# A change to a kernel

A Trainium2 kernel in raw Bass. Each change is traced through the code before it is run; then its result is given, and at the end why.

## The inputs

From the reference program:

~~~python
D_MODEL = 1024
BATCH = 1
SEQ = 512
DEPTH = 1
GRID_W = 64
CTX_LEN = 256
N_HEADS = 8
QK_NOPE_DIM = 64
QK_ROPE_DIM = 32
V_HEAD_DIM = 64
Q_LORA_RANK = 384
KV_LORA_RANK = 256
ROPE_THETA = 10000.0
CONV_DIM = 512
CONV_WIDTH = 3
D_FF = 2816
Q_BLOCK = 128
EPS = 1e-6
ATTN_DIM = N_HEADS * V_HEAD_DIM
KV_END = KV_LORA_RANK
KR_END = KV_END + QK_ROPE_DIM
Q_END = KR_END + Q_LORA_RANK
CX_END = Q_END + CONV_DIM
CB_END = CX_END + CONV_DIM
CC_END = CB_END + CONV_DIM
GA_END = CC_END + D_MODEL
GC_END = GA_END + D_MODEL
IN_COLS = GC_END
kernel_name = 'hybrid_mla_shortconv_convffn_dit_block'
_drawn_inputs = setup_inputs
def setup_inputs(seed: int = 0) -> dict:
    key = jax.random.key(seed)
    ks = jax.random.split(key, 24)
    L, D = DEPTH, D_MODEL
    def nrm(k, shape, fan_in, gain=1.0):
        return jax.random.normal(k, shape, jnp.float32) * (gain * fan_in ** -0.5)
    def norm_gain(k, shape):
        return 1.0 + 0.05 * jax.random.normal(k, shape, jnp.float32)
    def bias(k, shape):
        return 0.02 * jax.random.normal(k, shape, jnp.float32)
    return {
        'x': jax.random.normal(ks[0], (BATCH, SEQ, D), jnp.float32),
        'c': jax.random.normal(ks[1], (BATCH, D), jnp.float32),
        'ctx': jax.random.normal(ks[2], (BATCH, CTX_LEN, D), jnp.float32),
        'c_ctx': jax.random.normal(ks[3], (D,), jnp.float32),
        'w_ada': nrm(ks[4], (L, D, 6 * D), D, 0.5),
        'b_ada': bias(ks[5], (L, 6 * D)),
        'norm1_g': norm_gain(ks[6], (L, D)),
        'w_in': nrm(ks[7], (L, D, IN_COLS), D),
        'q_norm_g': norm_gain(ks[8], (L, Q_LORA_RANK)),
        'kv_norm_g': norm_gain(ks[9], (L, KV_LORA_RANK)),
        'w_uq': nrm(ks[10], (L, Q_LORA_RANK, N_HEADS * (QK_NOPE_DIM + QK_ROPE_DIM)), Q_LORA_RANK),
        'w_ukv': nrm(ks[11], (L, KV_LORA_RANK, N_HEADS * (QK_NOPE_DIM + V_HEAD_DIM)), KV_LORA_RANK),
        'conv_w': nrm(ks[12], (L, CONV_WIDTH, CONV_DIM), CONV_WIDTH),
        'conv_b': bias(ks[13], (L, CONV_DIM)),
        'w_attn_out': nrm(ks[14], (L, ATTN_DIM, D), ATTN_DIM),
        'w_conv_out': nrm(ks[15], (L, CONV_DIM, D), CONV_DIM),
        'w_o': nrm(ks[16], (L, D, D), D),
        'norm2_g': norm_gain(ks[17], (L, D)),
        'w_up': nrm(ks[18], (L, D, 2 * D_FF), D),
        'ffn_conv_w': nrm(ks[19], (L, CONV_WIDTH, 2 * D_FF), CONV_WIDTH),
        'ffn_conv_b': bias(ks[20], (L, 2 * D_FF)),
        'w_down': nrm(ks[21], (L, D_FF, D), D_FF),
        'final_g': norm_gain(ks[22], (D,)),
    }
def setup_inputs(seed=0):
    import zlib
    import numpy as np
    out = dict(_drawn_inputs(seed))
    spreads = {}
    factors = {'ctx': 8.0,
     'c_ctx': 4.159,
     'norm1_g': 3.045,
     'q_norm_g': 8.0,
     'kv_norm_g': 8.0,
     'w_uq': 4.16,
     'conv_b': 26.147,
     'norm2_g': 3.579,
     'ffn_conv_b': 8.0}
    for name, (base, spread) in spreads.items():
        noise = np.random.default_rng([zlib.crc32(name.encode()), seed]).standard_normal(out[name].shape)
        drawn = base * np.exp(spread * noise) if base else spread * noise
        out[name] = __import__('jax').numpy.asarray(drawn.astype(out[name].dtype))
    for name, factor in factors.items():
        out[name] = (out[name] * factor).astype(out[name].dtype)
    return out
~~~

## The kernel

This version passes the check below. Parts that the changes do not touch are left out, as marked.

~~~python
from contextlib import ExitStack
import numpy as np
import concourse.bass as bass
from concourse import mybir
F32 = mybir.dt.float32
F32R = mybir.dt.float32r
ACT = mybir.ActivationFunctionType
ALU = mybir.AluOpType
AX = mybir.AxisListType
P = 128
D = 1024
T = 512
C = 256
K = T + C
GRID_W = 64
HEADS = 8
NOPE, ROPE, VDIM = 64, 32, 64
QK = NOPE + ROPE
QR, KVR = 384, 256
CONV = 512
FF = 2816
# ... lines 22 to 30 left out
DT = D // P
QT, KVT, CT, FT = QR // P, KVR // P, CONV // P, FF // P
TT, CTT, KT = T // P, C // P, K // P
SCALE = float(QK) ** -0.5
HALVES = ((0, T // 2), (T // 2, T))
SLOTS = 4
RAW = 2
UNIT = 1024
BANK = 512
R_C, R_CC, R_BADA, R_N1, R_N2, R_FG = 0, 8, 16, 64, 72, 80
# ... lines 41 to 43 left out
R_CW = R_CB + CT
R_END0 = R_CW + 3 * CT
R_FW = P
R_FB = R_FW + 6 * FT
R_END = R_FB + 2 * FT
U_ADA = 0
U_KR = U_ADA + 2 * DT
U_UQ = (U_KR + 2, U_KR + 3, U_KR + 5, U_KR + 6)
# ... lines 52 to 56 left out
U_O = U_MERGE + 3 * DT
U_UP = U_O + DT
# ... lines 59 to 65 stand in the diff
    (j, n, at, size) for j in range(1, CT) for n, size in ((0, 8), (1, 8), (2, 6)) for at in range(0, 3 * DT, size))
# ... lines 67 to 73 stand in the diff
          rope_tab, out):
    stack = ExitStack()
    with stack:
        def sem(name):
            return stack.enter_context(nc.semaphore(name))
        def sb(name, shape, dt=F32, scope=stack):
            return scope.enter_context(nc.sbuf_tensor(name, shape, dt))
        raw = sb("raw", [P, RAW, UNIT])
        whi = sb("whi", [P, SLOTS, UNIT], F32R)
        wlo = sb("wlo", [P, SLOTS, UNIT], F32R)
        hhi = sb("hhi", [P, DT, T], F32R)
        hlo = sb("hlo", [P, DT, T], F32R)
        work = sb("work", [P, 6, T])
        tab = sb("tab", [P, T])
        ident = sb("ident", [P, P])
        ones = sb("ones", [P, P])
        eps = sb("eps", [P, 1])
        prm = sb("prm", [P, R_END])
        mod = sb("mod", [P, 6 * DT])
        shift = sb("shift", [P, 2, DT])
        gain0 = sb("gain0", [P, DT])
        gain = sb("gain", [P, 3, DT])
        cvec = sb("cvec", [P, DT, 2])
        sel = sb("sel", [4, 2])
        small = sb("small", [P, 32])
        early = ExitStack()
        xt = sb("xt", [P, TT, D], scope=early)
        lkhi = sb("lkhi", [P, DT, KVR], F32R, scope=early)
        lklo = sb("lklo", [P, DT, KVR], F32R, scope=early)
# ... lines 103 to 116 stand in the diff
        qlo = sb("qlo", [P, HEADS, T], F32R, scope=att)
        cq = ExitStack()
        cqhi = sb("cqhi", [P, QT, T], F32R, scope=cq)
        cqlo = sb("cqlo", [P, QT, T], F32R, scope=cq)
        krot = sb("krot", [P, K], scope=cq)
        krot2 = sb("krot2", [P, T], scope=cq)
        qtmp = sb("qtmp", [P, T], scope=cq)
# ... lines 124 to 127 left out
        ckhi = sb("ckhi", [P, KVT, K], F32R, scope=att)
# ... lines 129 to 133 left out
        ckraw = sb("ckraw", [P, KVT, K], scope=pr)
# ... lines 135 to 164 left out
        ps = stack.enter_context(nc.psum_tensor("ps", [P, 8, BANK], F32))
        def wide(bank):
            return ps[:, bank:bank + 2, :].rearrange("p b n -> p (b n)")[:, 0:K]
# ... lines 168 to 179 left out
        ada_loaded = [sem(f"ada_loaded{s}") for s in range(SLOTS)]
        win_loaded = [sem(f"win_loaded{s}") for s in range(RAW)]
        w_hi, w_lo, w_used = sem("w_hi"), sem("w_lo"), sem("w_used")
        S = {}
        def s(name):
            if name not in S:
                S[name] = sem(name)
            return S[name]
        def wait(e, semaphore, value):
            if not (isinstance(value, int) and value <= 0):
                e.wait_ge(semaphore, value)
# ... lines 191 to 208 left out
        def column_tile(slot, w, c0, kt=DT):
# ... lines 210 to 245 left out
        def split_hi(act, u, slot):
            arrived(act, u, slot)
            wait(act, w_used, u - SLOTS + 1)
            rv, hv, _ = views(u, slot)
            for n, (r, h) in enumerate(zip(rv, hv)):
                ins = nc.scalar.activation(h, r, ACT.Copy)
            ins.then_inc(w_hi, 1)
# ... lines 253 to 258 left out
        def used(e, u):
            e.wait_ge(w_used, u + 1)
        def query_ready(e, h):
            if h % 2 == 0:
                e.wait_ge(s("q_ps"), h // 2 + 1)
            else:
                used(e, U_UQ[h // 2])
        flat = work[:].rearrange("p a n -> p (a n)")
        sqk = [flat[:, m * K:(m + 1) * K] for m in range(2)]
        def qval(h):
            return (work[:, 3, :], qtmp[:])[h % 2]
        def probs(g):
            if g % 3 < 2:
                return prob[:, g % 3, :]
            return flat[:, 2 * T:2 * T + K]
        kraw = flat[:, 2 * T + K:2 * T + 2 * K]
        def neg_max(g):
            return small[:, 14 + g % 4:15 + g % 4]
# ... lines 277 to 280 left out
        k_rms, k_inv = small[:, 8:8 + KT], small[:, 18:18 + KT]
        q_rms = small[:, 4:4 + TT]
        q_scale = small[:, 26:26 + TT]
        def neg_bias(g):
            return small[:, g % 4:g % 4 + 1]
        conv_y = tab[:]
        def conv_x(j):
            return work[:, 1, :] if j else cx0[:]
        def conv_unit(j, n):
# ... lines 290 to 296 stand in the diff
        def tile_of(t, slot, k, n=P):
            return t[:, slot, k * n:(k + 1) * n]
        def mm3(pe, o, l, r, start, stop):
            pe.matmul(o, l[0], r[0], start=start, stop=False)
            pe.matmul(o, l[0], r[1], start=False, stop=False)
            return pe.matmul(o, l[1], r[0], start=False, stop=stop)
        def project(pe, o, slot, hi, lo, kt=DT, k0=0, start=True, stop=True):
            for k in range(kt):
                last = mm3(pe, o, (tile_of(whi, slot, k0 + k), tile_of(wlo, slot, k0 + k)),
                           (hi[:, k, :], lo[:, k, :]), start and k == 0, stop and k == kt - 1)
            return last
# ... lines 308 to 316 left out
        def _(sp):
            def rows_to(g, r0, a, n):
                sp.dma_start(G[r0:r0 + n, g, :], a).then_inc(s("prm_loaded" if g == 0 else "prm_ffn_loaded"), 16)
            fw = ffn_conv_w.rearrange("k (r n) -> (k r) n", n=P)
            small_loads = [
# ... lines 322 to 332 left out
            for n, v in enumerate((c.rearrange("a (r n) -> (a r) n", n=P), c_ctx.rearrange("(r n) -> r n", n=P))):
                sp.dma_start(G[n * DT:(n + 1) * DT, 3, :], v).then_inc(s("c_loaded"), 16)
            def token_load(t):
# ... lines 336 to 367 stand in the diff
                kr = raw[:, u % RAW, 0:DT // 2 * QK].rearrange("p (k n) -> p k n", n=QK)
                load(sp, u, u % SLOTS, [(kr[:, k:k + 2, :], rows_of(w_in, 4 * n + k, 4 * n + k + 2, KR_END - QK, QK)) for k in (0, 2)])
            def query_load(m):
                slot = U_UQ[m] % SLOTS
                view = raw[:, slot % RAW, 0:2 * QT * QK].rearrange("p (k h n) -> p k h n", k=QT, n=QK)
# ... lines 373 to 519 left out
        def _(act):
# ... lines 521 to 529 left out
            def upper_copy(t):
                act.wait_ge(s("xT_ps"), t + 1)
                nc.scalar.activation(xnT[:, 4:8, t * P:(t + 1) * P], ps[:, UPPER_BANK[t], :]
                                     .rearrange("p (k n) -> p k n", n=P), ACT.Copy).then_inc(s("xT_act"), 1)
            def token_rms(t):
                act.wait_ge(s(f"x_loaded{t}"), 16)
                wait(act, s("x_ssq"), t)
                nc.scalar.activation(flat[:, T:T + D], xt[:, t % TT, :], ACT.Square,
                                     accum_out=small[:, t:t + 1]).then_inc(s("x_ssq"), 1)
                act.wait_ge(s("x_ssq"), t + 1)
                nc.scalar.activation(small[:, 8 + t:9 + t], small[:, t:t + 1], ACT.Sqrt, bias=eps[:, 0:1],
# ... lines 541 to 553 stand in the diff
            def stream_hi(n):
                k, lo, hi, to, _, g = stream(n)
                act.wait_ge(s("mods1"), 2 * k + 2)
                act.wait_ge(s("xT_dve" if k < 4 else "xT_act"), TT if n < DT else KT)
# ... lines 558 to 592 stand in the diff
                nc.scalar.activation(kraw[:, lo:hi], ps[:, 6, 0:hi - lo], ACT.Copy).then_inc(s("k_raw"), 1)
            def keys_raw(pair):
                act.wait_ge(s("k_ps"), 2 * pair + 2)
# ... lines 596 to 619 stand in the diff
                nc.scalar.activation(conv_x(j), ps[:, 7, :], ACT.Copy).then_inc(s("c_x"), 1)
            def conv_mid(j):
                act.wait_ge(s("c_prod"), j + 1)
                wait(act, s("z_lo"), j)
                nc.scalar.activation(conv_y, conv_x(j), ACT.Identity, bias=prm[:, R_CB + j:R_CB + j + 1],
                                     scale=prm[:, R_CW + CT + j:R_CW + CT + j + 1]).then_inc(s("c_mid"), 1)
            def conv_hi(j):
                act.wait_ge(s("c_z"), j + 1)
                act.wait_ge(s("s_ps"), TT * (2 * j + 2))
                nc.scalar.activation(qhi[:, 2 * j + 1, :], conv_y, ACT.Copy).then_inc(s("z_hi"), 1)
# ... lines 630 to 647 stand in the diff
                    first_keys_raw(kt - 2)
                if kt == 3:
                    act.wait_ge(s("k_raw"), 2)
                    nc.scalar.activation(khi[0:NOPE, 0, :], kraw[0:NOPE, :], ACT.Copy).then_inc(s("k_hi"), 1)
                if kt == 4:
# ... lines 653 to 791 left out
            for d in Y_ACT:
                act.wait_ge(s("x3_rinv"), 1)
                act.wait_ge(s("y_ps"), d + 1)
                for t in range(TT):
                    nc.scalar.activation(yo[:, t, d * P:(d + 1) * P], ps[:, d, t * P:(t + 1) * P], ACT.Copy,
                                         scale=small[:, 4 + t:5 + t]).then_inc(s("y_act"), 1)
        @block.vector
        def _(dve):
            dve.wait_ge(s("chl_hi"), 1)
            nc.vector.tensor_tensor(out=chl[:, :, 2:4], in0=cvec[:], in1=chl[:, :, 0:2].bitcast(F32), op=ALU.subtract).then_inc(s("chl_lo"), 1)
            nc.vector.tensor_tensor(out=sel[:], in0=ident[0:4, 0:2], in1=ident[0:4, 2:4], op=ALU.add).then_inc(s("sel"), 1)
            def lower_copy(t):
                dve.wait_ge(s("xT_ps"), t + 1)
                nc.vector.tensor_copy(xnT[:, 0:4, t * P:(t + 1) * P], ps[:, LOWER_BANK[t], :]
                                      .rearrange("p (k n) -> p k n", n=P)).then_inc(s("xT_dve"), 1)
            def token_norm(t):
                dve.wait_ge(s("x_rms"), t + 1)
                nc.vector.reciprocal(small[:, 24 + t:25 + t], small[:, 8 + t:9 + t]).then_inc(s("x_rinv"), 1)
                dve.wait_ge(s("x_rinv"), t + 1)
# ... lines 811 to 822 stand in the diff
                dve.wait_ge(s("xT_dve" if k < 4 else "xT_act"), TT if n < DT else KT)
                nc.vector.tensor_scalar(ht[:, n % 2, 0:hi - lo], xnT[:, k, lo:hi], gain[:, g, k:k + 1],
                                        shift[:, g, k:k + 1], ALU.mult, ALU.add).then_inc(s("h_t"), 1)
            def stream_lo(n):
                k, lo, hi, src, dst, _ = stream(n)
                dve.wait_ge(s("h_t"), n + 1)
                dve.wait_ge(s("h_hi"), n + 1)
# ... lines 830 to 841 stand in the diff
            dve.wait_ge(s("prm"), 1)
# ... lines 843 to 873 stand in the diff
            for m in range(QT):
                dve.wait_ge(s("cq_hi"), m + 1)
                nc.vector.scalar_tensor_tensor(out=cqlo[:, m, :], in0=ps[:, m, :], scalar=prm[:, R_QG + m:R_QG + m + 1],
                                               in1=cqhi[:, m, :].bitcast(F32), op0=ALU.mult, op1=ALU.subtract).then_inc(s("cq_lo"), 1)
                if m >= 1:
# ... lines 879 to 900 stand in the diff
                dve.wait_ge(s("kr"), 5 + 2 * b)
                nc.vector.tensor_tensor(out=klo[NOPE:QK, b, :], in0=kr, in1=khi[NOPE:QK, b, :].bitcast(F32),
                                        op=ALU.subtract).then_inc(s("kr"), 1)
            def value_lo(kt):
                dve.wait_ge(s("v_hi"), kt + 1)
                nc.vector.tensor_tensor(out=vs[:, kt, :, VDIM:], in0=ps[:, VALUE_BANK[kt], :].rearrange("p (h n) -> p h n", n=VDIM),
                                        in1=vs[:, kt, :, 0:VDIM].bitcast(F32), op=ALU.subtract).then_inc(s("v_lo"), 1)
            def keys_lo(h):
                dve.wait_ge(s("k_hi"), h + 1)
# ... lines 910 to 931 stand in the diff
            def conv_product(j):
                used(dve, conv_unit(j, 1))
                dve.wait_ge(s("c_x"), j + 1)
                nc.vector.tensor_tensor(out=conv_x(j), in0=ps[:, 7, :], in1=conv_x(j), op=ALU.mult).then_inc(s("c_prod"), 1)
# ... lines 936 to 1120 left out
        def _(pe):
# ... lines 1122 to 1125 left out
            def unit(u):
                pe.wait_ge(w_lo, u + 1)
            def token_columns(t):
                pe.wait_ge(s("x_norm"), t + 1)
                if t == 2:
                    pe.wait_ge(s("prm"), 2)
                if t == 3:
                    pe.wait_ge(s("xT_act"), 1)
                if t >= TT:
                    pe.wait_ge(s("xT_dve"), t)
                    pe.wait_ge(s("xT_act"), t)
                for m in range(DT):
# ... lines 1138 to 1164 stand in the diff
                        last.then_inc(s("lat_ps"), 1)
                    elif m == QT + KVT - 1:
# ... lines 1167 to 1172 stand in the diff
            pe.transpose(ps[:, 7, 0:n], G[0:n, 0, :], ident[0:n, 0:n])
# ... lines 1174 to 1228 stand in the diff
                    unit(u)
                    if n > 0:
                        pe.wait_ge(s("c_x" if n == 1 else "c_prod"), j + 1)
                    elif j > 0:
                        pe.wait_ge(s("c_z"), j)
                for i in range(at, at + count):
                    k, term = i // 3, i % 3
                    last = pe.matmul(ps[:, 7, :], tile_of(wlo if term == 2 else whi, u % SLOTS, k),
# ... lines 1237 to 1255 stand in the diff
                if pair == 0:
                    wait(pe, s("k_raw"), part)
# ... lines 1258 to 1266 left out
            pe.wait_ge(s("ck_lo"), KVT)
            pe.wait_ge(s("ck_t"), KVT)
            pe.wait_ge(s("kr"), 4)
# ... lines 1270 to 1276 stand in the diff
                if kt < KT - 1:
                    last.then_inc(s("v_ps"), 1)
                else:
                    last.then_inc(w_used, 2)
# ... lines 1281 to 1288 left out
            for kt in range(3, KT):
                values(kt)
            def scores(g):
                h, t = g // TT, g % TT
                turn_free(pe, turn(g))
# ... lines 1294 to 1301 stand in the diff
                    last = mm3(pe, ps[:, 2 * (turn(g) % 2) + bank, 0:hi - lo], q,
                               (khi[0:QK, h % 2, lo:hi], klo[0:QK, h % 2, lo:hi]), True, True)
# ... lines 1304 to 1309 stand in the diff
                        last = pe.transpose(ps[:, 4 + half, (kt - lo) * P:(kt - lo + 1) * P], probs(g)[:, kt * P:(kt + 1) * P], ident[:])
                    last.then_inc(s("t_ps" if half else "t_ps0"), 1)
            def output(h, half, part):
                pe.wait_ge(s("pt_lo"), TT * h + 2 * half + 2)
# ... lines 1314 to 1492 left out
    table = np.zeros((2, 2, 2, axis // 2, T), np.float32)
    for a, at in enumerate((t // GRID_W, t % GRID_W)):
        ang = (inv[:, None] * at[None, :].astype(np.float32)).astype(np.float32)
        table[0, a] = np.cos(ang)
        table[1, a, 0] = -np.sin(ang)
        table[1, a, 1] = np.sin(ang)
# ... lines 1499 to 1516 left out
~~~

## The check

Each version is built for the chip and then run in the instruction-level simulator with its race detector on. The run must end, and the outputs must be finite and agree with the reference within bounds. A version can fail by a data race, a semaphore race, a deadlock, NaN or inf, wrong values, a read of memory that it has not written, or a refusal by the build. The simulator fills memory that was never written with NaN and refuses most reads of bytes that still belong to an earlier tile. The race detector takes semaphore waits and drains, with what follows from them, as order. Queue order serves between TensorE's matmuls and transposes, except in the row-tile case below; on another engine it does not order a compute instruction's write after an earlier compute instruction's read, whatever the distance. It also counts as data races, when nothing orders them, two engines on one PSUM bank and 32-partition quadrant, reads included; two matmuls from different row tiles of one tiling mode into one bank and quadrant; and two Pool instructions in which different Q7 cores both read or both write the same 16 partitions, the cores being counted from each operand's start partition. A wait on an engine's compute instruction covers its earlier compute instructions. Most reads of SBUF or PSUM bytes last written under another tensor's name are refused, padding included.

## Change 1, to the kernel above

~~~diff
--- before.py
+++ after.py
@@ -59,7 +59,8 @@
 U_DOWN = U_UP + 2 * FT
 U_ALL = U_DOWN + FT
 Y_ACT, Y_DVE = (1, 4, 6), (0, 2, 3, 5, 7)
-PAIR = 2 * P
+CHUNK = 2 * P
+CHUNKS = D // CHUNK
 LATENT_BANK = (0, 1, 2, 4, 6)
 LOWER_BANK, UPPER_BANK = (4, 6, 0, 2, 5, 5), (5, 1, 7, 5, 7, 7)
 CONV_TURNS = ((0, 2, 0, 12), (0, 2, 12, 12)) + tuple(
@@ -67,7 +68,8 @@
 X_AT, PRODUCT_AT, MID_AT = {4: 1, 14: 2, 24: 3}, {7: 1, 17: 2, 27: 3}, {8: 1, 17: 2, 27: 3}
 TAPS_AT, GATE_AT, Z_AT = {9: 1, 18: 2, 28: 3}, {1: 0, 11: 1, 21: 2, 31: 3}, {5: 0, 14: 1, 22: 2}
 ADA_ADDS = (5, 5, 5, 5, 4, 4, 4, 0)
-VALUE_BANK = (0, 1, 2, 3, 2, 3)
+VALUE_BANK = (3, 4, 5, 0, 3, 4)
+QUERY_BANK = (1, 2, 0)
 SPLIT_AT = {1: 2, 4: 3, 7: 4, 10: 5, 13: 6, 16: 7, 19: 8, 22: 9, 25: 10, 28: 11, 30: 12}
 def build(nc, x, c, ctx, c_ctx, w_ada, b_ada, norm1_g, w_in, q_norm_g, kv_norm_g, w_uq, w_ukv, conv_w,
           conv_b, w_attn_out, w_conv_out, w_o, norm2_g, w_up, ffn_conv_w, ffn_conv_b, w_down, final_g,
@@ -103,14 +105,13 @@
         adaraw = sb("adaraw", [P, SLOTS, UNIT], scope=early)
         chi = sb("chi", [P, DT, C], F32R, scope=early)
         clo = sb("clo", [P, DT, C], F32R, scope=early)
-        lqhi = sb("lqhi", [P, 2, QR], F32R, scope=early)
-        lqlo = sb("lqlo", [P, 2, QR], F32R, scope=early)
+        lqhi = sb("lqhi", [P, 3, QR], F32R, scope=early)
+        lqlo = sb("lqlo", [P, 3, QR], F32R, scope=early)
         ht = sb("ht", [P, 2, T], scope=early)
-        sb("gap5", [P, 512], scope=early)
         xnT = sb("xnT", [P, DT, K], scope=early)
-        sb("gap0", [P, 1024], scope=early)
+        sb("gap0", [P, 768], scope=early)
         chl = sb("chl", [P, DT, P], F32R, scope=early)
-        rows1 = sb("rows1", [4, PAIR], scope=early)
+        rows1 = sb("rows1", [4, T], scope=early)
         early.close()
         att = ExitStack()
         qhi = sb("qhi", [P, HEADS, T], F32R, scope=att)
@@ -290,7 +291,7 @@
             return (U_CX0, U_CC0)[n] if 3 * j + n < 2 else U_CONV + 3 * j + n - 2
         def latent_parts(k):
             return ((lkhi[:, k, :], lklo[:, k, :], raw[:, k % RAW, 0:KVR]),
-                    (lqhi[:, k % 2, :], lqlo[:, k % 2, :], raw[:, k % RAW, KVR:KVR + QR]))
+                    (lqhi[:, k % 3, :], lqlo[:, k % 3, :], raw[:, k % RAW, KVR:KVR + QR]))
         def stream(n):
             return (n, 0, T, hhi, hlo, 0) if n < DT else (n - DT, T, K, chi, clo, 1)
         G = flat[:, 0:4 * P].rearrange("p (g n) -> p g n", n=P)
@@ -336,32 +337,32 @@
                 wait(sp, s("xT_ps"), t - TT + 1)
                 rows = x[t * P:(t + 1) * P, :] if t < TT else ctx[(t - TT) * P:(t - TT + 1) * P, :]
                 sp.dma_start(xt[:, t % TT, :], rows).then_inc(s(f"x_loaded{t}"), 16)
-            def ada_load(k):
-                for u in (2 * k, 2 * k + 1):
-                    wait(sp, w_lo, u - SLOTS + 1)
-                    r = u % 2 * 4 * P
-                    view = adaraw[:, u % SLOTS, :].rearrange("p (k g n) -> p k g n", k=4, g=2)
-                    for g in range(2):
-                        src = w_ada[r:r + 4 * P, g * D + k * P:g * D + (k + 1) * P].rearrange("(k p) n -> p k n", p=P)
-                        sp.dma_start(view[:, :, g, :], src).then_inc(ada_loaded[u % SLOTS], 16)
+            def ada_load(u):
+                wait(sp, w_lo, u - SLOTS + 1)
+                at = u // 4 * CHUNK
+                for i in range(2):
+                    r = (u % 4 * 2 + i) * P
+                    src = w_ada[r:r + P, 0:2 * D].rearrange("p (g n) -> p g n", g=2)[:, :, at:at + CHUNK]
+                    dst = adaraw[:, u % SLOTS, i * T:(i + 1) * T].rearrange("p (g n) -> p g n", g=2)
+                    sp.dma_start(dst, src).then_inc(ada_loaded[u % SLOTS], 16)
             def latent_load(k):
                 wait(sp, s("win_lo"), k - RAW + 1)
                 for to, at, n in ((0, 0, KVR), (KVR, KR_END, QR)):
                     sp.dma_start(raw[:, k % RAW, to:to + n], w_in[k * P:(k + 1) * P, at:at + n]).then_inc(win_loaded[k % RAW], 16)
-            ada_load(0)
-            token_load(0)
-            for n in small_loads:
-                rows_to(*n)
-            for t in range(1, TT):
+            for t in range(TT):
+                ada_load(t)
                 token_load(t)
-            ada_load(1)
-            latent_load(0)
-            latent_load(1)
-            for k in range(2, DT):
-                ada_load(k)
-                latent_load(k)
-                if k in (3, 4):
-                    token_load(TT + k - 3)
+                if t == 0:
+                    for n in small_loads:
+                        rows_to(*n)
+            for c_ in range(CHUNKS):
+                latent_load(2 * c_)
+                latent_load(2 * c_ + 1)
+                if c_ in (1, 2):
+                    token_load(TT + c_ - 1)
+                if c_ + 1 < CHUNKS:
+                    for u in range(4 * c_ + 4, 4 * c_ + 8):
+                        ada_load(u)
             sp.dma_start(tab[64:P, :], rope_tab).then_inc(s("tab_loaded"), 16)
             for n in range(2):
                 u = U_KR + n
@@ -541,13 +542,13 @@
                                      scale=1.0 / D).then_inc(s("x_rms"), 1)
             def ada_hi(u):
                 split_hi(act, u, u % SLOTS)
-            def mod_rows1(k):
-                used(act, 2 * k + 1)
-                wait(act, s("cols1_ps"), k)
-                nc.scalar.activation(rows1[:], ps[0:4, 3, 0:PAIR], ACT.Copy).then_inc(s("rows1"), 1)
+            def mod_rows1(c_):
+                used(act, 4 * c_ + 3)
+                wait(act, s("cols1_ps"), c_)
+                nc.scalar.activation(rows1[:], ps[0:4, 3, :], ACT.Copy).then_inc(s("rows1"), 1)
             def latent_hi(k):
                 act.wait_ge(win_loaded[k % RAW], 32 * (k // RAW + 1))
-                wait(act, s("win_used"), k - 1)
+                wait(act, s("win_used"), k - 2)
                 for hi, lo, r in latent_parts(k):
                     ins = nc.scalar.activation(hi, r, ACT.Copy)
                 ins.then_inc(s("win_hi"), 1)
@@ -558,35 +559,35 @@
                 nc.scalar.activation(to[:, k, :], xnT[:, k, lo:hi], ACT.Identity, bias=shift[:, g, k:k + 1],
                                      scale=gain[:, g, k:k + 1]).then_inc(s("h_hi"), 1)
             ada_hi(0)
+            token_rms(0)
             ada_hi(1)
-            token_rms(0)
             token_rms(1)
             upper_copy(0)
+            ada_hi(2)
             token_rms(2)
+            upper_copy(1)
+            ada_hi(3)
             token_rms(3)
-            upper_copy(1)
+            mod_rows1(0)
             upper_copy(2)
-            ada_hi(2)
-            ada_hi(3)
             latent_hi(0)
             stream_hi(0)
+            stream_hi(1)
+            latent_hi(1)
             upper_copy(3)
-            for k in range(DT):
-                if k + 1 < DT:
-                    mod_rows1(k + 1)
-                if k + 2 < DT:
-                    ada_hi(2 * k + 4)
-                    ada_hi(2 * k + 5)
-                if k + 1 < DT:
-                    latent_hi(k + 1)
-                    stream_hi(k + 1)
-                if k in (4, 5):
-                    token_rms(k)
-                if k == 6:
-                    upper_copy(4)
-            upper_copy(5)
-            for n in range(DT, 2 * DT):
-                stream_hi(n)
+            for c_ in range(1, CHUNKS):
+                for u in range(4 * c_, 4 * c_ + 4):
+                    ada_hi(u)
+                mod_rows1(c_)
+                for k in (2 * c_, 2 * c_ + 1):
+                    latent_hi(k)
+                    stream_hi(k)
+                if c_ > 1:
+                    upper_copy(TT + c_ - 2)
+                if c_ < 3:
+                    token_rms(TT + c_ - 1)
+            for u in (U_KR, U_KR + 1):
+                split_hi(act, u, u % SLOTS)
             def first_keys_raw(part):
                 lo, hi = ((0, T), (T, K))[part]
                 act.wait_ge(s("k_ps"), part + 1)
@@ -596,24 +597,30 @@
                 act.wait_ge(s("k_lo_even"), pair)
                 act.wait_ge(s("k_lo_odd"), pair)
                 nc.scalar.activation(kraw, wide(2 * (key_turn(pair) % 2)), ACT.Copy).then_inc(s("k_raw"), 2)
+            for n in range(4):
+                stream_hi(DT + n)
             for m in range(QT):
                 act.wait_ge(s("lat_ps"), m + 1)
                 nc.scalar.activation(work[:, 3 + m, :], ps[:, m, :], ACT.Square).then_inc(s("p_sq"), 1)
                 nc.scalar.activation(cqhi[:, m, :], ps[:, m, :], ACT.Copy, scale=prm[:, R_QG + m:R_QG + m + 1]).then_inc(s("cq_hi"), 1)
-                split_hi(act, U_KR + m, (U_KR + m) % SLOTS)
-            act.wait_ge(s("qstat_ps"), 1)
-            nc.scalar.activation(q_rms, ps[:, 3, 0:TT], ACT.Sqrt, bias=eps[:, 0:1], scale=1.0 / QR).then_inc(s("q_rms"), 1)
+                if m < 2:
+                    stream_hi(DT + 4 + 2 * m)
+                    stream_hi(DT + 5 + 2 * m)
+            for u in U_UQ[0:2]:
+                split_hi(act, u, u % SLOTS)
             for m in range(KVT):
                 act.wait_ge(s("lat_ps"), QT + KVT + m + 1)
                 nc.scalar.activation(sqk[m], wide(4 + 2 * m), ACT.Square).then_inc(s("p_sq"), 1)
+            for m in range(KVT):
                 nc.scalar.activation(ckraw[:, m, :], wide(4 + 2 * m), ACT.Copy).then_inc(s("p_raw"), 1)
-                if m == 0:
-                    split_hi(act, U_UQ[1], U_UQ[1] % SLOTS)
             split_hi(act, U_CX0, U_CX0 % SLOTS)
-            act.wait_ge(s("kstat_ps"), 1)
-            nc.scalar.activation(k_rms, ps[:, 3, C:C + KT], ACT.Sqrt, bias=eps[:, 0:1], scale=1.0 / KVR).then_inc(s("k_rms"), 1)
-            nc.scalar.activation(small[:, 31:32], eps[:, 0:1], ACT.Exp).then_inc(s("table"), 1)
-            split_hi(act, U_UQ[2], U_UQ[2] % SLOTS)
+            def latent_rms():
+                act.wait_ge(s("qstat_ps"), 1)
+                nc.scalar.activation(q_rms, ps[:, 6, 0:TT], ACT.Sqrt, bias=eps[:, 0:1], scale=1.0 / QR).then_inc(s("q_rms"), 1)
+                act.wait_ge(s("kstat_ps"), 1)
+                nc.scalar.activation(k_rms, ps[:, 6, 8:8 + KT], ACT.Sqrt, bias=eps[:, 0:1], scale=1.0 / KVR).then_inc(s("k_rms"), 1)
+                nc.scalar.activation(small[:, 31:32], eps[:, 0:1], ACT.Exp).then_inc(s("table"), 1)
+                split_hi(act, U_UQ[2], U_UQ[2] % SLOTS)
             def conv_x_copy(j):
                 used(act, conv_unit(j, 0))
                 wait(act, s("c_tap"), 2 * j)
@@ -630,18 +637,20 @@
             for h in range(HEADS):
                 query_ready(act, h)
                 wait(act, s("q_lo"), h - 1)
-                nc.scalar.activation(qval(h)[0:NOPE, :], ps[0:NOPE, 4 + h % 3, :], ACT.Copy).then_inc(s("q_nope"), 1)
+                nc.scalar.activation(qval(h)[0:NOPE, :], ps[0:NOPE, QUERY_BANK[h % 3], :], ACT.Copy).then_inc(s("q_nope"), 1)
                 act.wait_ge(s("q_rope"), 3 * h + 3)
                 act.wait_ge(s("q_nope"), h + 1)
                 nc.scalar.activation(qhi[0:QK, h, :], qval(h)[0:QK, :], ACT.Copy).then_inc(s("q_hi"), 1)
+                if h == 0:
+                    latent_rms()
                 if h == 3:
                     conv_x_copy(0)
                 if h in (1, 3, 4, 5):
                     u = {1: U_UQ[3], 3: U_CC0, 4: U_V, 5: U_N}[h]
                     split_hi(act, u, u % SLOTS)
-                if 2 <= h < 2 + KVT:
-                    act.wait_ge(s("ck_t"), h - 1)
-                    nc.scalar.activation(ckhi[:, h - 2, :], ckraw[:, h - 2, :], ACT.Copy).then_inc(s("ck_hi"), 1)
+                if 4 <= h < 4 + KVT:
+                    act.wait_ge(s("ck_t"), h - 3)
+                    nc.scalar.activation(ckhi[:, h - 4, :], ckraw[:, h - 4, :], ACT.Copy).then_inc(s("ck_hi"), 1)
             act.wait_ge(s("q_lo"), HEADS - 1)
             for kt in range(KT):
                 if kt in (2, 3):
@@ -811,12 +820,14 @@
                 nc.vector.tensor_scalar(xt[:, t % TT, :], xt[:, t % TT, :], small[:, 24 + t:25 + t], None, ALU.mult).then_inc(s("x_norm"), 1)
             def ada_lo(u):
                 split_lo(dve, u, u % SLOTS, nc.vector)
-            def mods1(k):
-                dve.wait_ge(s("cols1_ps"), k + 1)
-                nc.vector.tensor_scalar(shift[:, :, k], ps[:, 3, PAIR:PAIR + 2], prm[:, R_BADA + k:R_BADA + k + 1], None,
-                                        ALU.add).then_inc(s("mods1"), 1)
-                nc.vector.tensor_scalar(gain[:, 0:2, k], ps[:, 3, PAIR + 2:PAIR + 4], prm[:, R_N1 + k:R_N1 + k + 1],
-                                        gain0[:, k:k + 1], ALU.mult, ALU.add).then_inc(s("mods1"), 1)
+            def mods1(c_):
+                dve.wait_ge(s("cols1_ps"), c_ + 1)
+                for j in range(2):
+                    k = 2 * c_ + j
+                    nc.vector.tensor_scalar(shift[:, :, k], ps[:, 3, 2 * j:2 * j + 2], prm[:, R_BADA + k:R_BADA + k + 1], None,
+                                            ALU.add).then_inc(s("mods1"), 1)
+                    nc.vector.tensor_scalar(gain[:, 0:2, k], ps[:, 3, 4 + 2 * j:6 + 2 * j], prm[:, R_N1 + k:R_N1 + k + 1],
+                                            gain0[:, k:k + 1], ALU.mult, ALU.add).then_inc(s("mods1"), 1)
             def stream_value(n):
                 k, lo, hi, _, _, g = stream(n)
                 dve.wait_ge(s("mods1"), 2 * k + 2)
@@ -830,12 +841,12 @@
                 nc.vector.tensor_tensor(out=dst[:, k, :], in0=ht[:, n % 2, 0:hi - lo], in1=src[:, k, :].bitcast(F32),
                                         op=ALU.subtract).then_inc(s("h_lo"), 1)
             ada_lo(0)
+            token_norm(0)
             ada_lo(1)
-            token_norm(0)
-            used(dve, 1)
-            nc.vector.tensor_copy(rows1[:], ps[0:4, 3, 0:PAIR]).then_inc(s("rows1"), 1)
             lower_copy(0)
             token_norm(1)
+            ada_lo(2)
+            lower_copy(1)
             dve.wait_ge(s("prm_ps"), 1)
             nc.vector.tensor_copy(prm[:, 2 * DT:R_END0], ps[:, 7, 0:R_END0 - 2 * DT]).then_inc(s("prm"), 1)
             nc.vector.tensor_copy(prm[:, R_FW:R_END], ps[:, 7, R_FW:R_END]).then_inc(s("prm"), 1)
@@ -843,31 +854,26 @@
             nc.vector.scalar_tensor_tensor(out=gain0[:], in0=prm[:, R_BADA + DT:R_BADA + 2 * DT], scalar=1.0, in1=prm[:, R_N1:R_N1 + DT],
                                            op0=ALU.add, op1=ALU.mult).then_inc(s("gain0"), 1)
             token_norm(2)
-            lower_copy(1)
+            ada_lo(3)
+            lower_copy(2)
+            token_norm(3)
             dve.wait_ge(s("gain0"), 1)
             mods1(0)
-            token_norm(3)
-            lower_copy(2)
-            ada_lo(2)
             lower_copy(3)
-            stream_value(0)
-            stream_lo(0)
-            ada_lo(3)
-            for k in range(DT):
-                if k + 2 < DT:
-                    ada_lo(2 * k + 4)
-                if k + 1 < DT:
-                    mods1(k + 1)
-                if k + 2 < DT:
-                    ada_lo(2 * k + 5)
-                if k + 1 < DT:
-                    stream_value(k + 1)
-                    stream_lo(k + 1)
-                if k in (4, 5):
-                    token_norm(k)
-                if k == 6:
-                    lower_copy(4)
-            lower_copy(5)
+            for k in range(2):
+                stream_value(k)
+                stream_lo(k)
+            for c_ in range(1, CHUNKS):
+                for u in range(4 * c_, 4 * c_ + 4):
+                    ada_lo(u)
+                mods1(c_)
+                for k in (2 * c_, 2 * c_ + 1):
+                    stream_value(k)
+                    stream_lo(k)
+                if c_ > 1:
+                    lower_copy(TT + c_ - 2)
+                if c_ < 3:
+                    token_norm(TT + c_ - 1)
             for n in range(DT, 2 * DT):
                 stream_value(n)
                 stream_lo(n)
@@ -879,22 +885,17 @@
                     dve.wait_ge(s("p_sq"), m + 1)
                     wait(dve, s("q_sum"), m - 1)
                     nc.vector.tensor_tensor(out=work[:, 3, :], in0=work[:, 3, :], in1=work[:, 3 + m, :], op=ALU.add).then_inc(s("q_sum"), 1)
-            dve.wait_ge(s("q_rms"), 1)
-            nc.vector.reciprocal(q_scale, q_rms).then_inc(s("q_rinv"), 1)
-            dve.wait_ge(s("q_rinv"), 1)
-            nc.vector.tensor_scalar(q_scale, q_scale, SCALE, None, ALU.mult).then_inc(s("q_rinv"), 1)
             dve.wait_ge(s("p_sq"), QT + 2)
             nc.vector.tensor_tensor(out=sqk[0], in0=sqk[0], in1=sqk[1], op=ALU.add).then_inc(s("k_ssq"), 1)
-            dve.wait_ge(s("k_rms"), 1)
-            nc.vector.reciprocal(k_inv, k_rms).then_inc(s("k_rinv"), 1)
             used(dve, U_KR + 1)
             dve.wait_ge(s("tab_loaded"), 16)
             kr, tmp = krot[NOPE:QK, :], krot2[NOPE:QK, :]
-            nc.vector.tensor_tensor(out=ps[NOPE:QK, 0, :], in0=ps[NOPE:QK, 0, :], in1=tab[NOPE:QK, :], op=ALU.mult).then_inc(s("kr"), 1)
-            nc.vector.tensor_tensor(out=tmp, in0=ps[QK:P, 0, :], in1=tab[QK:P, :], op=ALU.mult).then_inc(s("kr"), 1)
-            nc.vector.tensor_copy(kr[:, T:K], ps[NOPE:QK, 1, 0:C]).then_inc(s("kr"), 1)
+            kr_ps, kr_ctx = ps[:, 3, :], ps[:, 0, 0:C]
+            nc.vector.tensor_tensor(out=kr_ps[NOPE:QK, :], in0=kr_ps[NOPE:QK, :], in1=tab[NOPE:QK, :], op=ALU.mult).then_inc(s("kr"), 1)
+            nc.vector.tensor_tensor(out=tmp, in0=kr_ps[QK:P, :], in1=tab[QK:P, :], op=ALU.mult).then_inc(s("kr"), 1)
+            nc.vector.tensor_copy(kr[:, T:K], kr_ctx[NOPE:QK, :]).then_inc(s("kr"), 1)
             dve.wait_ge(s("kr"), 3)
-            nc.vector.tensor_tensor(out=kr[:, 0:T], in0=ps[NOPE:QK, 0, :], in1=tmp, op=ALU.add).then_inc(s("kr"), 1)
+            nc.vector.tensor_tensor(out=kr[:, 0:T], in0=kr_ps[NOPE:QK, :], in1=tmp, op=ALU.add).then_inc(s("kr"), 1)
             def rotary_key_split(b):
                 dve.wait_ge(s("kr"), 4)
                 nc.vector.tensor_copy(khi[NOPE:QK, b, :], kr).then_inc(s("kr"), 1)
@@ -910,22 +911,29 @@
                 nc.vector.tensor_tensor(out=klo[0:NOPE, 1, :], in0=kraw[NOPE:P, :], in1=khi[0:NOPE, 1, :].bitcast(F32),
                                         op=ALU.subtract).then_inc(s("k_lo_odd"), 1)
             for h in range(HEADS):
-                r1, r2 = ps[NOPE:QK, 4 + h % 3, :], work[NOPE:QK, 5, :]
+                r1, r2 = ps[NOPE:QK, QUERY_BANK[h % 3], :], work[NOPE:QK, 5, :]
                 query_ready(dve, h)
                 wait(dve, s("q_rope"), 3 * h)
                 for n, (r, at) in enumerate(((r1, NOPE), (r2, QK))):
-                    nc.vector.tensor_tensor(out=r, in0=ps[at:at + ROPE, 4 + h % 3, :], in1=tab[at:at + ROPE, :],
+                    nc.vector.tensor_tensor(out=r, in0=ps[at:at + ROPE, QUERY_BANK[h % 3], :], in1=tab[at:at + ROPE, :],
                                             op=ALU.mult).then_inc(s("q_rope"), 1)
                 dve.wait_ge(s("q_rope"), 3 * h + 2)
                 wait(dve, s("q_lo"), h - 1)
                 nc.vector.tensor_tensor(out=qval(h)[NOPE:QK, :], in0=r1, in1=r2, op=ALU.add).then_inc(s("q_rope"), 1)
-                if 1 <= h < 1 + KVT:
-                    m = h - 1
+                if h == 1:
+                    dve.wait_ge(s("q_rms"), 1)
+                    nc.vector.reciprocal(q_scale, q_rms).then_inc(s("q_rinv"), 1)
+                    dve.wait_ge(s("k_rms"), 1)
+                    nc.vector.reciprocal(k_inv, k_rms).then_inc(s("k_rinv"), 1)
+                    dve.wait_ge(s("q_rinv"), 1)
+                    nc.vector.tensor_scalar(q_scale, q_scale, SCALE, None, ALU.mult).then_inc(s("q_rinv"), 1)
+                if 3 <= h < 3 + KVT:
+                    m = h - 3
                     dve.wait_ge(s("k_spread"), 1)
                     nc.vector.scalar_tensor_tensor(out=ckraw[:, m, :], in0=ckraw[:, m, :], scalar=prm[:, R_KVG + m:R_KVG + m + 1],
-                                                   in1=wide(2), op0=ALU.mult, op1=ALU.mult).then_inc(s("ck_t"), 1)
-                if h in (4, 5):
-                    m = h - 4
+                                                   in1=wide(4), op0=ALU.mult, op1=ALU.mult).then_inc(s("ck_t"), 1)
+                if h in (5, 6):
+                    m = h - 5
                     dve.wait_ge(s("ck_hi"), m + 1)
                     nc.vector.tensor_tensor(out=cklo[:, m, :], in0=ckraw[:, m, :], in1=ckhi[:, m, :].bitcast(F32),
                                             op=ALU.subtract).then_inc(s("ck_lo"), 1)
@@ -1138,27 +1146,27 @@
                     last = pe.transpose(ps[:, (LOWER_BANK, UPPER_BANK)[m // 4][t], (m % 4) * P:(m % 4 + 1) * P],
                                         xt[:, t % TT, m * P:(m + 1) * P], ident[:])
                 last.then_inc(s("xT_ps"), 1)
-            def mod_sums(k):
-                wait(pe, s("rows1"), k)
-                wait(pe, s("mods1"), 2 * k)
-                for half in range(2):
-                    u = 2 * k + half
-                    unit(u)
-                    for i in range(4):
-                        for w in (whi, wlo):
-                            last = pe.matmul(ps[:, 3, 0:PAIR], chl[:, 4 * half + i, :], tile_of(w, u % SLOTS, i, PAIR),
-                                             start=half == 0 and i == 0 and w is whi, stop=half == 1 and i == 3 and w is wlo)
-                    last.then_inc(w_used, 1)
-            def mod_columns(k):
-                pe.wait_ge(s("rows1"), k + 1)
-                for g in range(2):
-                    last = pe.matmul(ps[:, 3, PAIR + 2 * g:PAIR + 2 * g + 2], rows1[:, g * P:(g + 1) * P], sel[:], start=True, stop=True)
+            def mod_sums(u):
+                c_, n = u // 4, u % 4
+                unit(u)
+                if n == 0:
+                    wait(pe, s("rows1"), c_)
+                    wait(pe, s("mods1"), 4 * c_)
+                for i in range(2):
+                    for w in (whi, wlo):
+                        last = pe.matmul(ps[:, 3, :], chl[:, 2 * n + i, :], tile_of(w, u % SLOTS, i, T),
+                                         start=n == 0 and i == 0 and w is whi, stop=n == 3 and i == 1 and w is wlo)
+                last.then_inc(w_used, 1)
+            def mod_columns(c_):
+                pe.wait_ge(s("rows1"), c_ + 1)
+                for m in range(4):
+                    last = pe.matmul(ps[:, 3, 2 * m:2 * m + 2], rows1[:, m * P:(m + 1) * P], sel[:], start=True, stop=True)
                 last.then_inc(s("cols1_ps"), 1)
             def latents(k, tiles):
                 pe.wait_ge(s("win_lo"), k + 1)
                 pe.wait_ge(s("h_lo"), k + 1)
                 for m in tiles:
-                    w = (tuple(t[:, k % 2, m * P:(m + 1) * P] for t in (lqhi, lqlo)) if m < QT else
+                    w = (tuple(t[:, k % 3, m * P:(m + 1) * P] for t in (lqhi, lqlo)) if m < QT else
                          tuple(t[:, k, (m - QT) * P:(m - QT + 1) * P] for t in (lkhi, lklo)))
                     last = mm3(pe, ps[:, LATENT_BANK[m], :], w, (hhi[:, k, :], hlo[:, k, :]), k == 0, k == DT - 1)
                     if k == DT - 1:
@@ -1167,6 +1175,8 @@
                         last.then_inc(s("win_used"), 1)
             mod_sums(0)
             token_columns(0)
+            mod_sums(1)
+            token_columns(1)
             pe.wait_ge(s("prm_loaded"), 16 * 8)
             pe.wait_ge(s("prm_ffn_loaded"), 16 * 3)
             n = R_END0 - 2 * DT
@@ -1174,55 +1184,63 @@
             pe.transpose(ps[:, 7, P:2 * P], G[:, 1, :], ident[:])
             n = R_END - 2 * P
             pe.transpose(ps[:, 7, 2 * P:R_END], G[0:n, 2, :], ident[0:n, 0:n]).then_inc(s("prm_ps"), 1)
-            token_columns(1)
+            mod_sums(2)
+            token_columns(2)
+            mod_sums(3)
             pe.wait_ge(s("sel"), 1)
             mod_columns(0)
-            token_columns(2)
             token_columns(3)
-            mod_sums(1)
             pe.wait_ge(s("xT_dve"), TT)
             pe.wait_ge(s("xT_act"), 2)
-            for k in range(DT):
-                latents(k, (0, 1))
-                if k + 1 < DT:
-                    mod_columns(k + 1)
-                latents(k, (2, 3, 4))
-                if k + 2 < DT:
-                    mod_sums(k + 2)
-                if k in (5, 6):
-                    token_columns(k - 1)
+            every = range(QT + KVT)
+            for c_ in range(CHUNKS):
+                latents(2 * c_, every)
+                if c_ + 1 < CHUNKS:
+                    for u in range(4 * c_ + 4, 4 * c_ + 8):
+                        mod_sums(u)
+                    latents(2 * c_ + 1, (0,))
+                    mod_columns(c_ + 1)
+                    latents(2 * c_ + 1, (1, 2, 3, 4))
+                else:
+                    latents(2 * c_ + 1, every)
+                if c_ in (1, 2):
+                    token_columns(TT + c_ - 1)
+            pe.wait_ge(s("mods1"), 2 * DT)
+            for n in range(2):
+                u = U_KR + n
+                unit(u)
+                project(pe, ps[:, 3, :], u % SLOTS, hhi[:, 4 * n:4 * n + 4, :], hlo[:, 4 * n:4 * n + 4, :], kt=DT // 2,
+                        start=n == 0, stop=n == 1)
             pe.wait_ge(s("xT_dve"), KT)
             pe.wait_ge(s("xT_act"), KT)
+            pe.wait_ge(s("cq_lo"), 1)
             for k in range(DT):
+                u = U_KR + k // 4
                 pe.wait_ge(s("h_lo"), DT + k + 1)
                 for m in range(KVT):
                     last = mm3(pe, ps[:, 5 + 2 * m, 0:C], tuple(t[:, k, m * P:(m + 1) * P] for t in (lkhi, lklo)),
                                (chi[:, k, :], clo[:, k, :]), k == 0, k == DT - 1)
                     if k == DT - 1:
                         last.then_inc(s("lat_ps"), 1)
-            pe.wait_ge(s("q_sum"), QT - 1)
-            for t in range(TT):
-                last = pe.matmul(ps[:, 3, t:t + 1], work[:, 3, t * P:(t + 1) * P], ones[:, 0:1], start=True, stop=True)
-            last.then_inc(s("qstat_ps"), 1)
-            pe.wait_ge(s("cq_lo"), QT)
-            for n in range(2):
-                u = U_KR + n
-                unit(u)
-                if n == 1:
-                    pe.wait_ge(s("k_ssq"), 1)
-                    pe.wait_ge(s("q_rms"), 1)
-                    for t in range(KT):
-                        last = pe.matmul(ps[:, 3, C + t:C + t + 1], sqk[0][:, t * P:(t + 1) * P], ones[:, 0:1], start=True, stop=True)
-                    last.then_inc(s("kstat_ps"), 1)
-                project(pe, ps[:, 1, 0:C], u % SLOTS, chi[:, 4 * n:4 * n + 4, :], clo[:, 4 * n:4 * n + 4, :], kt=DT // 2,
-                        start=n == 0, stop=n == 1)
-                project(pe, ps[:, 0, :], u % SLOTS, hhi[:, 4 * n:4 * n + 4, :], hlo[:, 4 * n:4 * n + 4, :], kt=DT // 2,
-                        start=n == 0, stop=n == 1).then_inc(w_used, 1)
-            pe.wait_ge(s("k_rinv"), 1)
-            for t in range(KT):
-                last = pe.matmul(ps[:, 2 + t // TT, t % TT * P:(t % TT + 1) * P], k_inv[:, t:t + 1].to_broadcast([P, P]), ident[:],
-                                 start=True, stop=True)
-            last.then_inc(s("k_spread"), 1)
+                last = mm3(pe, ps[:, 0, 0:C], (tile_of(whi, u % SLOTS, k % 4), tile_of(wlo, u % SLOTS, k % 4)),
+                           (chi[:, k, :], clo[:, k, :]), k == 0, k == DT - 1)
+                if k % 4 == 3:
+                    last.then_inc(w_used, 1)
+            def latent_sums():
+                pe.wait_ge(s("q_sum"), QT - 1)
+                for t in range(TT):
+                    last = pe.matmul(ps[:, 6, t:t + 1], work[:, 3, t * P:(t + 1) * P], ones[:, 0:1], start=True, stop=True)
+                last.then_inc(s("qstat_ps"), 1)
+                pe.wait_ge(s("k_ssq"), 1)
+                for t in range(KT):
+                    last = pe.matmul(ps[:, 6, 8 + t:9 + t], sqk[0][:, t * P:(t + 1) * P], ones[:, 0:1], start=True, stop=True)
+                last.then_inc(s("kstat_ps"), 1)
+            def spread_inverse():
+                pe.wait_ge(s("k_rinv"), 1)
+                for t in range(KT):
+                    last = pe.matmul(ps[:, 4 + t // TT, t % TT * P:(t % TT + 1) * P], k_inv[:, t:t + 1].to_broadcast([P, P]), ident[:],
+                                     start=True, stop=True)
+                last.then_inc(s("k_spread"), 1)
             def conv_piece(j, n, at, count):
                 u = conv_unit(j, n)
                 if at == 0:
@@ -1237,19 +1255,26 @@
                                      (hlo if term == 1 else hhi)[:, k, :], start=i == 0, stop=i == 3 * DT - 1)
                 if at + count == 3 * DT:
                     last.then_inc(w_used, 1)
-            pe.wait_ge(s("p_raw"), KVT)
+            pe.wait_ge(s("cq_lo"), QT)
             for h in range(HEADS):
                 unit(U_UQ[h // 2])
+                if h == 2:
+                    pe.wait_ge(s("kr"), 3)
                 wait(pe, s("q_rope"), 3 * (h - 2))
                 wait(pe, s("q_nope"), h - 2)
                 slot = U_UQ[h // 2] % SLOTS
                 for k in range(QT):
                     w = tuple(t[:, slot, (2 * k + h % 2) * P:(2 * k + h % 2 + 1) * P] for t in (whi, wlo))
-                    last = mm3(pe, ps[:, 4 + h % 3, :], w, (cqhi[:, k, :], cqlo[:, k, :]), k == 0, k == QT - 1)
+                    last = mm3(pe, ps[:, QUERY_BANK[h % 3], :], w, (cqhi[:, k, :], cqlo[:, k, :]), k == 0, k == QT - 1)
                 last.then_inc(s("q_ps") if h % 2 == 0 else w_used, 1)
-                if h < 4:
-                    conv_piece(0, 0, 6 * h, 6)
-                elif h > 4:
+                if h == 1:
+                    pe.wait_ge(s("p_raw"), KVT)
+                    latent_sums()
+                if 1 <= h < 4:
+                    conv_piece(0, 0, 8 * (h - 1), 8)
+                if h == 2:
+                    spread_inverse()
+                if h >= 5:
                     conv_piece(0, 1, 8 * (h - 5), 8)
             def keys(pair, part):
                 lo, hi = ((0, T), (T, K))[part]
@@ -1270,7 +1295,7 @@
             unit(U_V)
             def values(kt):
                 slot = U_V % SLOTS
-                wait(pe, s("v_lo"), kt - 1 if kt >= 4 else 0)
+                wait(pe, s("v_lo"), kt - 3 if kt >= 4 else 0)
                 for k in range(KVT):
                     last = mm3(pe, ps[:, VALUE_BANK[kt], :], (ckhi[:, k, kt * P:(kt + 1) * P], cklo[:, k, kt * P:(kt + 1) * P]),
                                (tile_of(whi, slot, k, 512), tile_of(wlo, slot, k, 512)), k == 0, k == KVT - 1)
@@ -1294,8 +1319,9 @@
                 if g == 0:
                     pe.wait_ge(s("q_lo"), HEADS)
                     pe.wait_ge(s("kr"), 8)
+                    pe.wait_ge(s("v_lo"), KT - 2)
                 if g == 1:
-                    pe.wait_ge(s("v_lo"), KT)
+                    pe.wait_ge(s("v_lo"), KT - 1)
                 pe.wait_ge(s(("k_lo_even", "k_lo_odd")[h % 2]), h // 2 + 1)
                 q = tuple(x_[0:QK, h, t * P:(t + 1) * P] for x_ in (qhi, qlo))
                 for bank, lo, hi in ((1, T, K), (0, 0, T)):
@@ -1304,6 +1330,8 @@
                 last.then_inc(s("s_ps"), 1)
             def transposes(g):
                 pe.wait_ge(s("p_norm"), g + 1)
+                if g == 0:
+                    pe.wait_ge(s("v_lo"), KT)
                 for half, lo, hi in ((0, 0, 4), (1, 4, KT)):
                     wait(pe, s("pt_lo" if half else "pt_lo0"), g)
                     for kt in range(lo, hi):
~~~

### Trace

1. Hunks in order.
 - Constants: `CHUNK`/`CHUNKS`, new `VALUE_BANK`, `QUERY_BANK = (1, 2, 0)`.
 - Early SBUF: `lqhi`/`lqlo` have 3 slots, `gap5` goes, `gap0` shrinks, `rows1` becomes [4, 512].
 - `latent_parts` uses `k % 3`.
 - SP: `ada_load(u)` loads 512-wide chunks, and the load order is new.
 - ACT: `mod_rows1`, `latent_hi`, the prologue, and statistics moved into `latent_rms()` after head 0.
 - DVE: `mods1` per chunk, new prologue, `kr_ps` in bank 3 and `kr_ctx` in bank 0, reciprocals at h == 1, `wide(4)` for the spread.
 - PE: `mod_sums(u)`, `mod_columns(c_)`, rope-key projection moved earlier, `latent_sums()` after head 1, `spread_inverse()` after head 2, new waits on `v_lo`.

2. Early layout in words. `lqhi` starts at 16384; `lqlo` 17536, `ht` 18688, `xnT` 19712 to 25856, `gap0` to 26624, `chl` to 27648, `rows1` to 28160. `chl` stays where it was (+768 −512 −256). `chi` and `clo` are unmoved at 12288 and 14336. Growth is 1 KiB; the total cannot be formed because other scopes are left out.

3. Do the printed attention buffers hit live early ones? `cqhi` (8192) to `krot` (ending 12032) lie on `adaraw`, which is dead once PE has met `w_lo` 16, and `lat_ps` follows that. `krot2` (12032 to 12544) and `qtmp` (to 13056) reach `chi`. `krot2` is written after `used(dve, U_KR + 1)`, counted by the last context matmul; `qtmp` is written after a later query. Both are ordered. The place of `ckraw` is not shown.

4. Ada chunk, u = 0, 7, 15. Unit u = 4c+n loads rows `(u % 4 * 2 + i) * P`, and `mod_sums` takes `chl[:, 2 * n + i, :]` with a 512-wide tile: 2·512 = 1024 = UNIT. Two DMAs of 16 per unit give 32, the same count as before. Columns m = 0, 1 are shifts and m = 2, 3 gains; `mods1` reads `2*j` and `4+2*j`, which agrees. For unit 4, `wait(pe, s("mods1"), 4 * c_)` wants 4, and chunk 0 makes 2·2 = 4. Bank 3 is therefore read out before being restarted.

5. Can the prologue stall? ACT `mod_rows1(0)` wants `w_used` 4; PE `mod_sums(3)` needs DVE `ada_lo(3)`, which comes after `token_norm(2)` and the `prm` copies; those need only `prm_ps`, issued after `token_columns(1)`. PE then reaches `mod_columns(0)`, DVE `mods1(0)`, and the streams follow. Middle trip c_ = 1: PE `latents(2)`, `mod_sums(8..11)`, `mod_columns(2)` and `token_columns(4)` need ACT chunk 2 up to `mod_rows1(2)`, ahead of `upper_copy(4)`. Last trip: `latent_hi(7)` wants `win_used` 5, given after `latents(4)`. SP's `ada_load(12)` wants `w_lo` 9, from DVE's chunk 2. Nothing there closes a cycle.

6. `lq` slot reuse: k overwrites the slot of k−3, and `wait(act, s("win_used"), k - 2)` means latents 0..k−3 are done. Right count. The low half's engine code is left out.

7. Bank 3 for the rope key follows `pe.wait_ge(s("mods1"), 2 * DT)` (16 = 4 chunks × 4). Bank 0 for `kr_ctx` follows `cq_lo` 1, which comes after ACT's Square and Copy of bank 0. Banks 1 and 2 for heads 0 and 1 follow `cq_lo` QT; bank 0 for head 2 follows `kr` 3. Is PE's wait on `cq_lo` 1 circular? DVE first needs context streams up to `h_hi` 16; ACT issues four before `lat_ps` 1 and two more after each of m = 0 and 1, and those `lat_ps` counts come from PE work already issued. It is not.

8. Now the moved statistics. What does `latent_sums` read? `work[:, 3, t * P:(t + 1) * P]`, the sum of squares of the query latent that DVE accumulates in `work[:, 3, :]`. The removed code did this before any query head: PE waited `q_sum`, and ACT waited `qstat_ps` before entering the head loop. Now PE calls it under `if h == 1:`, after both head 0 and head 1 have been issued.

9. Does something else write `work[:, 3, :]` meanwhile? `qval(h)` returns `(work[:, 3, :], qtmp[:])[h % 2]`, unchanged, so `qval(0)` is that same buffer. ACT at h = 0 runs `query_ready(act, 0)`, which needs `q_ps` 1, then `nc.scalar.activation(qval(h)[0:NOPE, :], ...)`, writing `work[0:64, 3, :]`. `wait(act, s("q_lo"), h - 1)` is void at h = 0. `latent_rms()`, holding the `qstat_ps` wait, comes only after that write.

10. Is there an order on the PE side? PE increments `q_ps` with head 0's last matmul, issues head 1 (its `q_rope` and `q_nope` waits have negative values), waits `p_raw` 2, then in `latent_sums` waits `q_sum` 2. None of these follows from or precedes ACT's `q_nope` write: `p_raw` and `q_sum` both come earlier. The read of partitions 0 to 63 and the write are unordered.

11. DVE does the same to partitions 64 to 95: at h = 0 it writes `qval(h)[NOPE:QK, :]` after `q_rope` 2 with no wait on `qstat_ps`. The bytes also carry the wrong meaning: if the overwrite wins, `q_rms` is the root of a sum of raw query values, possibly of a negative number. ACT's write even has head 1's matmuls (9 of 512 columns) as a head start.

12. Does the key half share the fault? `sqk[0]` is `flat[:, 0:768]`, work rows 0 and 1. `r2` is row 5 and `qval(0)` row 3, so no printed head-0 write touches it. `conv_x_copy(0)` writes `cx0`. That part closes by address.

13. Remaining places. Stats in bank 6 follow `p_raw` KVT, after ACT's reads of `wide(6)`. `spread_inverse` writes banks 4 and 5, also after `p_raw`; DVE reads them after `k_spread`. No deadlock: ACT's `latent_rms` needs PE through head 1 only, and DVE's h == 1 block needs that ACT step. `VALUE_BANK` repeats bank 3 for kt 0 and 4, and bank 4 for kt 1 and 5; `kt - 3` gives `v_lo` 1 and 2, enough.

14. Weighing. The build has no visible objection, and no cycle was found. The query-statistics read of `work[:, 3, :]` stands unordered against ACT's and DVE's head-0 writes on every schedule. The Trainium skill's big-picture page says engines run independently and synchronise only by semaphores, and no semaphore joins these accesses. Wrong values or NaN would follow, but the race detector should report this first. Forecast: a data race on SBUF.

Verdict before the run: it fails with a data race (chance of passing: 4 in 100).

### Result

The version failed with a data race.

~~~text
RaceCondition: Single-core race (core 0)
WRITE(work) without proper synchronization with prior op WRITE(work) which is DVE instruction #92, but this WRITE is only synchronized with DVE instructions through #91.
Prior Instruction I-2189 : DVE TensorTensor wait:S[q_sum]>=1 out=[dt.float32@work_set+1536:[[3072, 128], [1, 512]]] in=[dt.float32@work_set+1536:[[3072, 128], [1, 512]], dt.float32@work_set+2560:[[3072, 128], [1, 512]]] op=AluOpType.add  update:S[q_sum]++1
Current Instruction I-1003 : ACT Activation wait:S[q_ps]>=1 out=[dt.float32@work_set+1536:[[3072, 64], [1, 512]]] in=[dt.float32@ps_set+512:[[4096, 64], [1, 512]], 0, 1, 0] func=ActivationFunctionType.Copy  update:S[q_nope]++1
~~~

## Trying a fix

Steps 8 to 11 found it: ACT I-1003 overwrites row 3 (`work_set+1536`), synchronized through DVE #91, not the second `q_sum` add, I-2189 (#92). The sum needs row 4. Also, `latent_sums` lost the `q_rms` wait, so its key matmuls race ACT's `q_rms` read in bank 6.

~~~diff
--- before.py
+++ after.py
@@ -617,6 +617,6 @@
             def latent_rms():
                 act.wait_ge(s("qstat_ps"), 1)
+                act.wait_ge(s("kstat_ps"), 1)
                 nc.scalar.activation(q_rms, ps[:, 6, 0:TT], ACT.Sqrt, bias=eps[:, 0:1], scale=1.0 / QR).then_inc(s("q_rms"), 1)
-                act.wait_ge(s("kstat_ps"), 1)
                 nc.scalar.activation(k_rms, ps[:, 6, 8:8 + KT], ACT.Sqrt, bias=eps[:, 0:1], scale=1.0 / KVR).then_inc(s("k_rms"), 1)
                 nc.scalar.activation(small[:, 31:32], eps[:, 0:1], ACT.Exp).then_inc(s("table"), 1)
@@ -885,5 +885,5 @@
                     dve.wait_ge(s("p_sq"), m + 1)
                     wait(dve, s("q_sum"), m - 1)
-                    nc.vector.tensor_tensor(out=work[:, 3, :], in0=work[:, 3, :], in1=work[:, 3 + m, :], op=ALU.add).then_inc(s("q_sum"), 1)
+                    nc.vector.tensor_tensor(out=work[:, 4, :], in0=work[:, 2 + m, :], in1=work[:, 3 + m, :], op=ALU.add).then_inc(s("q_sum"), 1)
             dve.wait_ge(s("p_sq"), QT + 2)
             nc.vector.tensor_tensor(out=sqk[0], in0=sqk[0], in1=sqk[1], op=ALU.add).then_inc(s("k_ssq"), 1)
@@ -1230,5 +1230,5 @@
                 pe.wait_ge(s("q_sum"), QT - 1)
                 for t in range(TT):
-                    last = pe.matmul(ps[:, 6, t:t + 1], work[:, 3, t * P:(t + 1) * P], ones[:, 0:1], start=True, stop=True)
+                    last = pe.matmul(ps[:, 6, t:t + 1], work[:, 4, t * P:(t + 1) * P], ones[:, 0:1], start=True, stop=True)
                 last.then_inc(s("qstat_ps"), 1)
                 pe.wait_ge(s("k_ssq"), 1)
~~~

Only the first add, #90, now reads row 3, and head 0's write already follows #91 through `cq_lo` 3 and `q_ps`. Row 4 has no printed writer before `latent_rms`; `kraw` comes later. Waiting for `kstat_ps` before both reads keeps PE and ACT apart in bank 6, without a cycle, because `k_ssq` precedes the DVE head loop. The remaining risk is left-out code: another user of row 4, aliases of `ckraw`, or Pool's order. Chance of passing: 77 in 100.

The patched version passed the check.

The run bears out the row 4 sum and shows no race in bank 6; the bank 6 hunk was not tested alone, nor the patched version on a chip. It cures the fault.

"needs row 4" is too strong: `qstat_ps` waits ahead of both ACT's and DVE's head-0 writes to row 3 could also serve (not run). "Row 4 has no printed writer" is false: the `m == 1` Square and both adds write it.

## Why change 1 failed

The deciding rule, that engines are ordered only through semaphores, stands on the skill's big-picture page. Before the change, ACT met `qstat_ps` ahead of the head loop, and PE raised it only after `q_sum` 2; that kept the whole sum ahead of head 0. A chip is harmed too: PE reads the row for its sums after head 1 with nothing holding ACT's overwrite back, so the statistics likely take in query values (not run).

The trace in hindsight. Steps 8 to 10 decided it. The trace named PE's later read as the pair; the message names DVE's add, and the same missing wait causes both.

Step 10 is false in "`p_raw` and `q_sum` both come earlier": for `q_sum`, ACT's write is ordered after `cq_lo` 3 alone, and the second add follows that on DVE.

Step 5 is false in "those need only `prm_ps`": `token_norm(2)` also waits `x_rms` 3, which ACT's `token_rms(2)` supplies.

Step 11 is inexact in "a sum of raw query values": head 0's writes reach partitions 0 to 95 only, so partitions 96 to 127 would still add their squares to the sum.

Steps 12 and 13 missed a second pair: the dropped `q_rms` wait left PE's key sums unordered against ACT's read in bank 6. The message does not name it, and no run showed it.

Step 2's total and step 6's low half rested on left-out lines. The passing run shows no deadlock in the order that steps 5, 7 and 13 cleared.

To carry over. When a step is moved into or behind a loop, list the waits that go with it and check whether a trip that now comes before it writes a buffer that the step, or the work that feeds it, still writes or reads; a wait on one DVE result does not cover an add issued after it.
